# A change to a kernel

A Trainium2 kernel in raw Bass. Each change is traced through the code before it is run; then its result is given, and at the end why.

## The inputs

From the reference program:

~~~python
D_MODEL = 1024
BATCH = 1
SEQ = 512
DEPTH = 2
GRID_W = 64
N_HEADS = 16
N_KV_HEADS = 4
HEAD_DIM = D_MODEL // N_HEADS
GROUP = N_HEADS // N_KV_HEADS
Q_BLOCK = 128
ROPE_THETA = 10000.0
ATTN_QKV = N_HEADS * HEAD_DIM + 2 * N_KV_HEADS * HEAD_DIM
GLA_HEADS = 4
GLA_DK = D_MODEL // 2 // GLA_HEADS
GLA_DV = D_MODEL // GLA_HEADS
GLA_QK = GLA_HEADS * GLA_DK
GLA_V = GLA_HEADS * GLA_DV
GATE_RANK = 16
GATE_TAU = 16.0
GLA_CHUNK = 64
GLA_IN = 2 * GLA_QK + 2 * GLA_V + 2 * GATE_RANK
D_FF = 4 * D_MODEL
N_MIXERS = 2
N_ATTN = (DEPTH + 1) // 2
N_GLA = DEPTH // 2
EPS = 1e-6
DEPTH_2 = 1
CHUNK = 64
HEAD_DIM_2 = 64
A_HEADS = 4
A_LEFT_CHUNKS = 8
A_MAX_REL = 128
B_HEADS = 4
C_HEADS = 4
IDX_HEADS = 4
IDX_DIM = 64
TOPK_MAX = 256
N_BRANCH = 3
MIX_W = 256
D_FF_2 = 2816
CONV_W = 3
NEG = -1e30
N_IN = sum(COL_SIZES)
_drawn_inputs = setup_inputs
def setup_inputs(seed=0):
    out = dict(first_inputs(seed))
    for name, value in second_inputs(seed + 1).items():
        if name != "x":
            out[name + "_2"] = value
    return out
def setup_inputs(seed=0):
    import zlib
    import numpy as np
    out = dict(_drawn_inputs(seed))
    spreads = {}
    factors = {'attn_q_norm': 5.477,
     'attn_k_norm': 5.869,
     'b_ada_2': 2.711,
     'b_gate_2': 27.701,
     'rel_table_2': 4.588,
     'conv_b_2': 8.0,
     'gla_b_gate': 2.755}
    for name, (base, spread) in spreads.items():
        noise = np.random.default_rng([zlib.crc32(name.encode()), seed]).standard_normal(out[name].shape)
        drawn = base * np.exp(spread * noise) if base else spread * noise
        out[name] = __import__('jax').numpy.asarray(drawn.astype(out[name].dtype))
    for name, factor in factors.items():
        out[name] = (out[name] * factor).astype(out[name].dtype)
    return out
~~~

## The kernel

This version passes the check below. Parts that the changes do not touch are left out, as marked.

~~~python
from contextlib import ExitStack
import numpy as np
import concourse.bass as bass
import concourse.mybir as mybir
F32 = mybir.dt.float32
F32R = mybir.dt.float32r
ALU = mybir.AluOpType
ACT = mybir.ActivationFunctionType
AX = mybir.AxisListType.X
P = 128
S = 512
D = 1024
KT = D // P
TT = S // P
# ... lines 15 to 19 left out
MLP_UNITS = D_FF // 256
# ... lines 21 to 29 left out
N_QKV, N_PROJ, N_MLP, N_GLA, N_MIX, N_GATE = 6, 4, 2 * MLP_UNITS, 13, 10, 16
N_FFN = 3 * FFN_UNITS
B_QKV = 0
B_WO0 = B_QKV + N_QKV
B_MLP0 = B_WO0 + N_PROJ
# ... lines 35 to 44 left out
PRM = {}
# ... lines 46 to 52 left out
IDENT, HALVES, ROT_A, ROT_B, CAUSAL, ADMIT = (P * i for i in range(6))
RESET = 6 * P
N_CON = RESET + S
def build(nc, xT_d, wb_d, ada_d, prm_d, con_d, rope_d, gup_d, rel_d, sel_d, out_d):
    with ExitStack() as ctx:
        def sb(name, shape, dt=F32, scope=ctx):
            return scope.enter_context(nc.sbuf_tensor(name, shape, dt))
        def sem(name):
            return ctx.enter_context(nc.semaphore(name))
        x = sb("x", [P, KT, S])
        h_hi = sb("h_hi", [P, KT, S], F32R)
        h_lo = sb("h_lo", [P, KT, S], F32R)
# ... lines 65 to 70 left out
        modT = sb("modT", [P, 48])
        gain2 = sb("gain2", [P, 4, KT])
        sq = sb("sq", [P, 2, 1024])
        rstd = sb("rstd", [P, S])
        cact = sb("cact", [P, KT])
        identr = sb("identr", [P, P], F32R)
        ps = ctx.enter_context(nc.psum_tensor("ps", [P, 8, S], F32))
        trow = sq[:].rearrange("p a (b s) -> p (a b) s", s=S)
        def pc(name, i=0, n=1):
            return prm[:, PRM[name] + i:PRM[name] + i + n]
        def mat(at):
            return con[:, at:at + P]
        def scoped(specs):
            with ExitStack() as scope:
                return {n: sb(n, s, d, scope) for n, s, d in specs}
# ... lines 86 to 101 stand in the diff
        with ExitStack() as scope:
            gl = {n: sb(n, s, F32, scope) for n, s in [
                ("g_q", [P, 2, GLA_H, S]), ("g_k", [P, 2, GLA_H, S]), ("g_v", [P, TT, D]), ("g_r", [P, KT, S]),
                ("g_a", [P, 2, TT, P]), ("g_dec", [P, 2, GLA_H, NCH]), ("g_tot", [P, GLA_H, NCH])]}
            with ExitStack() as s2:
                gl.update({n: sb(n, s, F32, s2) for n, s in [
                    ("g_x", [P, GLA_H, S]), ("g_t", [P, GLA_H, S]), ("g_z", [32, S]), ("g_up", [32, 2, S])]})
            with ExitStack() as s2:
                gl.update({n: sb(n, s, F32, s2) for n, s in [
                    ("g_s", [P, 2, NCH, GLA_DV]), ("g_kd", [P, 2, S]), ("g_kt", [P, 2, TT, P])]})
        with ExitStack() as scope:
            mx = {n: sb(n, s, d, scope) for n, s, d in [("x_yhi", [P, 6, S], F32R), ("x_ylo", [P, 6, S], F32R)]}
            with ExitStack() as s2:
                mx.update({n: sb(n, s, d, s2) for n, s, d in [
# ... lines 116 to 143 left out
        x_in = [sem(f"x_in{c}") for c in range(4)]
        prm_in, con_in, rope_in, rope2_in, gup_in = map(sem, ("prm_in", "con_in", "rope_in", "rope2_in", "gup_in"))
        ones_set, ident_set = sem("ones_set"), sem("ident_set")
        w_in = [sem("w_in0"), sem("w_in1")]
        hi_done, split_done = sem("hi_done"), sem("split_done")
        block_done = sem("block_done")
        n_sq, n_ssq, n_std = sem("n_sq"), sem("n_ssq"), sem("n_std")
        n_row, n_hi, n_app = sem("n_row"), sem("n_hi"), sem("n_app")
        chain = sem("dve_chain")
        achain = sem("act_chain")
        out_st = sem("out_st")
# ... lines 155 to 163 left out
        def split_hi(act, b, slot):
            act.wait_ge(w_in[slot], _land(b, slot))
            if not (isinstance(b, int) and b < 2):
                act.wait_ge(block_done, b - 1)
            act.activation(w_hi[:, slot], w_raw[:, slot], ACT.Copy).then_inc(hi_done, 1)
        def _land(b, slot):
            return 16 * (b // 2 + 1) if isinstance(b, int) else (b - slot) * 8 + 16
        def split_lo(dve, b, slot):
            dve.wait_ge(hi_done, b + 1)
            dve.tensor_tensor(w_lo[:, slot], w_raw[:, slot], w_hi[:, slot].bitcast(F32), ALU.subtract).then_inc(split_done, 1)
        def quarter_hi(act, b, slot, i):
            if i == 0:
                act.wait_ge(w_in[slot], _land(b, slot))
                act.wait_ge(block_done, b - 1)
            w = slice(512 * i, 512 * i + 512)
            ins = act.activation(w_hi[:, slot, w], w_raw[:, slot, w], ACT.Copy)
            if i == 3:
                ins.then_inc(hi_done, 1)
        def quarter_lo(dve, b, slot, i):
            if i == 0:
                dve.wait_ge(hi_done, b + 1)
            w = slice(512 * i, 512 * i + 512)
            ins = dve.tensor_tensor(w_lo[:, slot, w], w_raw[:, slot, w], w_hi[:, slot, w].bitcast(F32), ALU.subtract)
            if i == 3:
                ins.then_inc(split_done, 1)
        def next_hi(act, b, slot):
            if not (isinstance(b, int) and b >= N_BLOCKS):
                split_hi(act, b, slot)
        def next_lo(dve, b, slot):
            if not (isinstance(b, int) and b >= N_BLOCKS):
                split_lo(dve, b, slot)
        def three(pe, out, w, h, start, stop):
            pe.matmul(out, w[0], h[0], start=start, stop=False)
            pe.matmul(out, w[0], h[1], start=False, stop=False)
            return pe.matmul(out, w[1], h[0], start=False, stop=stop)
        def wtile(slot, at):
            return w_hi[:, slot, at:at + P], w_lo[:, slot, at:at + P]
        def pe_block(pe, b, slot, hh, pair, rows=None, ntiles=2, each=None, tiles=range(KT)):
            pe.wait_ge(split_done, b + 1)
            for k in tiles:
                if rows is not None:
                    pe.wait_ge(n_app, rows + k + 1)
                if each is not None:
                    each(k)
                for n in range(ntiles):
                    last = three(pe, ps[:, 2 * pair + n, :], wtile(slot, k * 256 + n * P),
                                 (hh[0][:, k, :], hh[1][:, k, :]), k == 0, k == KT - 1)
            return last.then_inc(block_done, 1) if KT - 1 in tiles else last
        def pe_token_block(pe, b, slot, pair, width=256, count=True, after=None):
            pe.wait_ge(split_done, b + 1)
            for t in range(TT):
                out = ps[:, 2 * pair + t // 2, (t % 2) * 256:(t % 2) * 256 + width]
                for k in range(KT):
                    rows = slice(t * P, (t + 1) * P)
                    w = slice(k * 256, k * 256 + width)
                    pe.matmul(out, h_hi[:, k, rows], w_hi[:, slot, w], start=k == 0, stop=False)
                    pe.matmul(out, h_lo[:, k, rows], w_hi[:, slot, w], start=False, stop=False)
                    last = pe.matmul(out, h_hi[:, k, rows], w_lo[:, slot, w], start=False, stop=k == KT - 1)
                if after is not None and t < TT - 1:
                    after(t)
            return last.then_inc(block_done, 1) if count else last
        def pair_(i):
            return ps[:, 2 * i:2 * i + 2, :]
        HH = (h_hi, h_lo)
# ... lines 228 to 257 left out
        def dve_norm_h(dve, n, m, gain, shift=None):
            dve_rstd(dve, n)
            for k in range(KT + 1):
                if k < KT:
                    if k >= 4:
                        dve.wait_ge(n_app, 8 * n + k - 3)
                    dve.scalar_tensor_tensor(out=trow[:, k % 4], in0=x[:, k, :], scalar=gain[:, k:k + 1], in1=rstd[:],
                                             op0=ALU.mult, op1=ALU.mult).then_inc(n_row, 1)
                if k >= 1:
# ... lines 267 to 269 left out
                    hi = h_hi[:, i, :].bitcast(F32)
                    if shift is None:
                        dve.tensor_tensor(h_lo[:, i, :], trow[:, i % 4], hi, ALU.subtract).then_inc(n_app, 1)
                    else:
                        dve.scalar_tensor_tensor(out=h_lo[:, i, :], in0=trow[:, i % 4], scalar=shift[:, i:i + 1], in1=hi,
                                                 op0=ALU.add, op1=ALU.subtract).then_inc(n_app, 1)
        def dve_norm_x(dve, n, gain):
            dve_rstd(dve, n)
            for k in range(KT):
                dve.scalar_tensor_tensor(out=x[:, k, :], in0=x[:, k, :], scalar=gain[:, k:k + 1], in1=rstd[:],
                                         op0=ALU.mult, op1=ALU.mult).then_inc(n_app, 1)
        def dve_norm_add(dve, n, gain):
            dve_rstd(dve, n)
            for k in range(KT + 1):
                if k < KT:
                    if k >= 4:
                        dve.wait_ge(n_app, 8 * n + k - 3)
                    dve.scalar_tensor_tensor(out=trow[:, k % 4], in0=y[:, k, :], scalar=gain[:, k:k + 1], in1=rstd[:],
                                             op0=ALU.mult, op1=ALU.mult).then_inc(y_row, 1)
                if k >= 1:
                    i = k - 1
                    dve.wait_ge(y_row, 8 * ynorms[n] + i + 1)
                    dve.tensor_tensor(x[:, i, :], x[:, i, :], trow[:, i % 4], ALU.add).then_inc(n_app, 1)
        y_row = sem("y_row")
        ynorms = {6: 0, 8: 1}
        proj_ev = sem("proj_ev")
        def proj_pair(i, j):
            return 3 if i < 2 and j == 0 else j % 2
        def pe_proj(pe, i, b0, hh, n, bank, each, tiles=range(KT)):
# ... lines 299 to 315 left out
        def dve_proj(dve, i, b0, dst, add):
            for j in range(4):
                b = b0 + j
                dve.wait_ge(block_done, b + 1)
                d = dst[:, 2 * j:2 * j + 2, :]
                if add:
                    dve.tensor_tensor(d, d, pair_(proj_pair(i, j)), ALU.add).then_inc(proj_ev, 1)
                else:
                    dve.tensor_copy(d, pair_(proj_pair(i, j))).then_inc(proj_ev, 1)
                if j < 3:
                    next_lo(dve, b + 2, b % 2)
        class Attention:
            def __init__(self, name, heads, causal, wide, nmax, total, rinv, ph, pl, th, tl):
                self.heads, self.causal, self.wide = heads, causal, wide
                self.nmax, self.total, self.rinv, self.ph, self.pl, self.th, self.tl = nmax, total, rinv, ph, pl, th, tl
                self.n = TT * heads
                self.S, self.top, self.exp, self.ri, self.hi, self.lo, self.T, self.th_c, self.tl_c, self.PV, self.oh, self.ol = (
                    sem(name + k) for k in ("_scores", "_max", "_exp", "_rinv", "_p_hi", "_p_lo", "_turned", "_t_hi", "_t_lo", "_pv", "_o_hi", "_o_lo"))
            def part(self, ap, u):
                n = self.tiles(u) * P
                return ap[:, u % 2 * 3 * P:u % 2 * 3 * P + n] if self.causal else ap[:, u % 2, 0:n]
            def tiles(self, u):
                return u % TT + 1 if self.causal else TT
# ... lines 339 to 341 left out
        def turned_places(A, th, u):
            qt, n = u % TT, A.tiles(u)
            if A.wide:
                return [(th[:, (u // TT) % 2, :, qt * P:(qt + 1) * P], 0, n)]
            if qt < 2:
                return [(th[:, (0, P)[qt]:(P, 3 * P)[qt]].rearrange("p (c q) -> p c q", q=P), 0, n)]
            body = th[:, 3 * P:9 * P].rearrange("p (c q) -> p c q", q=2 * P)[:, :, (qt - 2) * P:(qt - 1) * P]
            return [(body, 0, 3)] + ([(th[:, 9 * P:10 * P].rearrange("p (c q) -> p c q", q=P), 3, 1)] if qt == 3 else [])
        def wait_turned(engine, A, u):
            head, qt = divmod(u, TT)
            if A.wide and qt == 0 and head >= 2:
                engine.wait_ge(A.PV, TT * (head - 1))
            if A.causal and head >= 1:
                engine.wait_ge(A.PV, 2 * head + qt // 2 - 1)
        def pe_attend(pe, A, u0, u1, operands, values_of, first, second=None, third=None, fill=None):
            def scores(u):
                head, qt = divmod(u, TT)
# ... lines 359 to 365 stand in the diff
                three(pe, ps[:, 6 + u % 2, 0:nk], (qh[r, q], ql[r, q]), (kh[r, 0:nk], kl[r, 0:nk]), True, True).then_inc(A.S, 1)
            def turn(u):
                pe.wait_ge(A.lo, u + 1)
                if u >= 2:
                    pe.wait_ge(A.th_c, u - 1)
                    pe.wait_ge(A.tl_c, u - 1)
                for src, bank in ((A.ph, 2), (A.pl, 4)):
                    for c in range(A.tiles(u)):
                        w = slice(c * P, (c + 1) * P)
                        last = pe.transpose(ps[:, bank + u % 2, w].bitcast(F32R), A.part(src, u)[:, w], identr[:])
                last.then_inc(A.T, 1)
            def values(u):
                head, c = divmod(u, TT)
                if u == u0 + (0 if A.wide else 1) and third is not None:
                    third()
                if c < 2 and head >= 2:
                    pe.wait_ge(A.ol, head - 1)
                if A.wide:
                    if c == 0:
                        pe.wait_ge(A.th_c, TT * head + TT)
                        pe.wait_ge(A.tl_c, TT * head + TT)
                    last = three(pe, ps[:, head % 2, :], values_of(head, c), (A.th[:, head % 2, c, :], A.tl[:, head % 2, c, :]),
                                 c == 0, c == TT - 1)
                else:
                    pe.wait_ge(A.th_c, u + 1)
                    pe.wait_ge(A.tl_c, u + 1)
                    for k in range(c + 1):
                        at, n = pair_block(c // 2, k)
                        last = three(pe, ps[:, head % 2, (c + 1) * P - n:(c + 1) * P], values_of(head, k),
                                     (A.th[:, at:at + n], A.tl[:, at:at + n]), k == 0, k == c)
                last.then_inc(A.PV, 1)
# ... lines 397 to 408 left out
        def act_attend(act, A, u0, u1, source, dst, beside=None):
            def probs(u):
                act.wait_ge(A.top, u + 1)
                if u >= 3 and not A.causal:
                    act.wait_ge(A.lo, u - 2)
                n = A.tiles(u) * P
                act.activation(p_s[:, u % 3, 0:n], source(u), ACT.Exp, bias=A.nmax[:, u:u + 1],
                               accum_out=A.total[:, u:u + 1]).then_inc(A.exp, 1)
            def hi(u):
# ... lines 418 to 421 left out
                act.activation(A.part(A.ph, u), p_s[:, u % 3, 0:n], ACT.Copy, scale=A.rinv[:, u:u + 1]).then_inc(A.hi, 1)
            def turned(u):
                act.wait_ge(A.T, u + 1)
                wait_turned(act, A, u)
                src = ps[:, 2 + u % 2, :].rearrange("p (c q) -> p c q", q=P)
                for dst_, c, n in turned_places(A, A.th, u):
                    ins = act.activation(dst_, src[:, c:c + n, :], ACT.Copy)
                ins.then_inc(A.th_c, 1)
                if A.causal:
                    src = ps[:, 4 + u % 2, :].rearrange("p (c q) -> p c q", q=P)
                    for dst_, c, n in turned_places(A, A.tl, u):
                        ins = act.activation(dst_, src[:, c:c + n, :], ACT.Copy)
                    ins.then_inc(A.tl_c, 1)
            def out(head):
                r = slice(64 * (head % 2), 64 * (head % 2) + 64)
                act.wait_ge(A.PV, (TT if A.wide else 2) * (head + 1))
                act.activation(dst(head)[0][r], ps[r, head % 2, :], ACT.Copy).then_inc(A.oh, 1)
# ... lines 439 to 450 left out
        def dve_attend(dve, A, u0, u1, top, dst, beside=None):
            def rinv(u):
                dve.wait_ge(A.exp, u + 1)
                dve.reciprocal(A.rinv[:, u:u + 1], A.total[:, u:u + 1]).then_inc(A.ri, 1)
            def lo(u):
                dve.wait_ge(A.hi, u + 1)
# ... lines 457 to 460 left out
                dve.scalar_tensor_tensor(out=A.part(A.pl, u), in0=p_s[:, u % 3, 0:n], scalar=A.rinv[:, u:u + 1],
                                         in1=A.part(A.ph, u).bitcast(F32), op0=ALU.mult, op1=ALU.subtract).then_inc(A.lo, 1)
            def turned(u):
                if A.causal:
                    return
                dve.wait_ge(A.T, u + 1)
                wait_turned(dve, A, u)
                src = ps[:, 4 + u % 2, :].rearrange("p (c q) -> p c q", q=P)
                for dst_, c, n in turned_places(A, A.tl, u):
                    ins = dve.tensor_copy(dst_, src[:, c:c + n, :])
                ins.then_inc(A.tl_c, 1)
            def out(head):
                r = slice(64 * (head % 2), 64 * (head % 2) + 64)
                dve.wait_ge(A.oh, head + 1)
                hi, low = dst(head)
                dve.tensor_tensor(low[r], ps[r, head % 2, :], hi[r].bitcast(F32), ALU.subtract).then_inc(A.ol, 1)
            lag = 10 if A.wide else 7
            for s in range(u0, u1 + lag):
                if u0 <= s - 2 < u1:
                    lo(s - 2)
                if u0 <= s - 1 < u1:
                    rinv(s - 1)
                if s < u1:
                    top(s)
                if u0 <= s - 4 < u1:
                    turned(s - 4)
                if u0 <= s - lag < u1 and (s - lag) % TT == TT - 1:
# ... lines 488 to 498 stand in the diff
                if a == 0:
                    pe.wait_ge(con_in, 16)
                pe.wait_ge(a_raw, a + 1)
                if a >= 1:
                    pe.wait_ge(a_rows, a)
                for i in range(2):
                    pe.matmul(ps[:, 4 + i, :], mat(HALVES), at_["a_sq"][:, a % 2, i * S:(i + 1) * S], start=True, stop=True)
                for i in range(2):
                    last = pe.matmul(ps[:, 6 + i, :], mat(ROT_A), at_["a_g"][:, a % 2, i * S:(i + 1) * S], start=True, stop=True)
                last.then_inc(a_aux, 1)
            for j in range(N_QKV):
                b = B_QKV + j
# ... lines 511 to 533 stand in the diff
                act.wait_ge(a_aux, a + 1)
                if a >= 1:
                    act.wait_ge(a_rows, a)
                alink(act, act.activation(two(at_["a_rs"][:]), ps[:, 4:6, :], ACT.Ln, bias=pc("eps"), scale=1.0 / HD))
                act.activation(at_["a_rs"][:], at_["a_rs"][:], ACT.Exp, scale=-0.5).then_inc(a_rs, 1)
# ... lines 539 to 566 stand in the diff
                dve.wait_ge(a_aux, a + 1)
# ... lines 568 to 574 stand in the diff
                    ins = dve.tensor_tensor(at_["a_rot"][:, i * S:(i + 1) * S], ps[:, 6 + i, :], at_["a_sin"][:], ALU.mult)
                link(dve, ins)
                link(dve, dve.tensor_tensor(at_["a_rot"][:], at_["a_rot"][:], at_["a_g"][:, a % 2], ALU.add))
                dve.wait_ge(a_rs, a + 1)
# ... lines 579 to 604 stand in the diff
            if not (isinstance(u, int) and u < 2):
                pe.wait_ge(m_relu, c - 1)
            pe_block(pe, b, slot, HH, par, rows=rows)
        def mlp_out(pe, i, u, par, b, slot, after=None):
            c = MLP_UNITS * i + u
            pe.wait_ge(m_lo, c + 1)
            pe.wait_ge(split_done, b + 1)
            for q in range(4):
                if not (isinstance(u, int) and u == 0 and q < 2):
                    pe.wait_ge(m_add, 4 * c + q - 1)
                for k in range(2):
                    for n in range(2):
                        last = three(pe, ps[:, 4 + 2 * (q % 2) + n, :], wtile(slot, k * 1024 + (2 * q + n) * P),
                                     (ml["m_hi"][:, par, k, :], ml["m_lo"][:, par, k, :]), k == 0, k == 1)
                last.then_inc(m_out if q < 3 else block_done, 1)
                if after is not None:
                    after(q)
        def mlp_pe(pe, i, b0, n, after_norm=None):
            mlp_in(pe, i, 0, 0, b0, b0 % 2, rows=8 * (n - 1))
            def turn(it):
                for d in (1, 2):
                    mlp_in(pe, i, it * 2 + d, d % 2, it * 4 + (b0 + 2 * d - 1), (b0 + 1) % 2)
                    mlp_out(pe, i, it * 2 + (d - 1), (d - 1) % 2, it * 4 + (b0 + 2 * d), b0 % 2)
# ... lines 628 to 633 left out
            def after(q):
# ... lines 635 to 639 left out
        def mlp_act_in(act, i, u, par, b, slot, more=True):
            c = MLP_UNITS * i + u
            act.wait_ge(block_done, b + 1)
            if not (isinstance(u, int) and i == 0 and u < 2):
                act.wait_ge(m_lo, c - 1)
            act.activation(ml["m_r"][:, par].rearrange("p (a s) -> p a s", a=2), pair_(par), ACT.Relu).then_inc(m_relu, 1)
            split_hi(act, b + 2, slot)
            act.wait_ge(m_sq, c + 1)
            act.activation(ml["m_hi"][:, par], ml["m_r"][:, par].rearrange("p (a s) -> p a s", a=2), ACT.Copy).then_inc(m_hi, 1)
            if more:
                split_hi(act, b + 3, 1 - slot)
        def mlp_act(act, i, b0, n):
            mlp_act_in(act, i, 0, 0, b0, b0 % 2, more=False)
            def turn(it):
                for d in (1, 2):
                    mlp_act_in(act, i, it * 2 + d, d % 2, it * 4 + (b0 + 2 * d - 1), (b0 + 1) % 2)
# ... lines 656 to 664 left out
        def mlp_dve_add(dve, i, u, q, b):
# ... lines 666 to 668 left out
            else:
                dve.wait_ge(block_done, b + 1)
# ... lines 671 to 673 left out
            dve.tensor_tensor(xd, xd, pair_(2 + q % 2), ALU.add).then_inc(m_add, 1)
        def mlp_dve_in(dve, i, u, par, b, slot, prev=True):
# ... lines 676 to 678 left out
            dve.tensor_tensor(r, r, r, ALU.mult).then_inc(m_sq, 1)
# ... lines 680 to 685 left out
            dve.tensor_tensor(ml["m_lo"][:, par], r.rearrange("p (a s) -> p a s", a=2), ml["m_hi"][:, par].bitcast(F32),
                              ALU.subtract).then_inc(m_lo, 1)
# ... lines 688 to 691 left out
        def mlp_dve(dve, i, b0):
            mlp_dve_in(dve, i, 0, 0, b0, b0 % 2, prev=False)
            def turn(it):
                for d in (1, 2):
                    mlp_dve_in(dve, i, it * 2 + d, d % 2, it * 4 + (b0 + 2 * d - 1), (b0 + 1) % 2)
# ... lines 697 to 704 left out
        g_ev, g_ev2, g_log, g_xr, g_x2, g_b, g_e1, g_e2, g_qk = map(sem, (
# ... lines 706 to 798 left out
        def gla_act(act, b0):
# ... lines 800 to 817 left out
            def turned(h):
                for d in range(2):
                    act.wait_ge(g_kT, 2 * h + d + 1)
                    if h >= 1:
                        act.wait_ge(g_ckv, 4 * h)
                    act.activation(gl["g_kt"][:, d], ps[:, half_of(h) + 2 * d + 1, :].rearrange("p (t k) -> p t k", t=TT), ACT.Copy).then_inc(g_kc, 1)
# ... lines 824 to 866 left out
        def gla_dve(dve, b0):
# ... lines 868 to 941 left out
            def root(h):
                dve.wait_ge(g_rt, h + 1)
                for i in range(2):
                    if h == 0 and i == 0:
                        dve.wait_ge(n_app, 24)
                    ins = dve.scalar_tensor_tensor(out=sq[:, 1, i * S:(i + 1) * S], in0=ps[:, half_of(h) + i, :], scalar=pc("out_g", i),
                                                   in1=rstd[:], op0=ALU.mult, op1=ALU.mult)
                ins.then_inc(g_or, 1)
# ... lines 950 to 1020 left out
        X = Attention("x", 12, True, False, mx["x_nmax"], mx["x_sum"], mx["x_rinv"], mx["x_ph"], mx["x_pl"], mx["x_th"], mx["x_tl"])
# ... lines 1022 to 1157 left out
        def mix_dve(dve, b0):
            def tokens(i, n0, n1):
                return pair_(i).rearrange("p a (b n) -> p (a b) n", n=256)[:, :, n0:n1]
            def rope(a):
# ... lines 1162 to 1171 left out
                dst = mx["x_qi"][:] if a == 1 else two(mx["x_rot"][:])
                dve.tensor_tensor(dst, two(mx["x_rot"][:]), two(mx["x_g"][:]), ALU.add).then_inc(x_rot, 1)
                dve.wait_ge(x_rot, a + 1)
                if a != 1:
# ... lines 1176 to 1178 left out
                    hi, lo, n = (mx["c_kh"], mx["c_kl"], 1) if a == 0 else (mx["c_qh"], mx["c_ql"], 2)
# ... lines 1180 to 1194 left out
            def top_k(r0, r1):
                for r in range(r0, r1):
                    at = [0, 0]
# ... lines 1198 to 1209 left out
            def top(u):
                head, qt = divmod(u, TT)
# ... lines 1212 to 1314 left out
        def merge_act(act, b0):
            for p in range(4):
                for br in range(3):
# ... lines 1318 to 1321 left out
                    for n in range(2):
                        ins = act.activation(mx["x_gate"][:, br, n * S:(n + 1) * S], ps[:, 2 * gate_pair(p, br) + n, :], ACT.Sigmoid,
                                             bias=pc("b_gate", 8 * br + 2 * p + n))
# ... lines 1325 to 1358 left out
        def ffn_up(pe, u, b, slot, rows=None):
# ... lines 1360 to 1363 left out
        def ffn_down(pe, u, b, slot, after=None):
# ... lines 1365 to 1380 left out
        def ffn_pe(pe, b0, n):
# ... lines 1382 to 1391 left out
            ffn_down(pe, FFN_UNITS - 1, b0 + 3 * FFN_UNITS - 1, (b0 + 3 * FFN_UNITS - 1) % 2,
                     after=lambda q: pe_ssq(pe, n, q - 2, 2) if q >= 2 else None)
            pe_ssq(pe, n, 2, 2)
            pe_ssq(pe, n, 3, 2)
        def ffn_act(act, b0, n):
            def unit(u, b, d, first=False, last=False):
# ... lines 1398 to 1403 left out
                for i in range(2):
                    ins = act.activation(ff["f_c"][:, p_, i * S:(i + 1) * S], ps[:, i, :], ACT.Identity,
                                         bias=ff["f_prm"][:, p_, 4 * i + 3:4 * i + 4], scale=ff["f_prm"][:, p_, 4 * i + 2:4 * i + 3])
# ... lines 1407 to 1425 left out
        def ffn_dve(dve, b0):
            def params(u, d):
                at = PRM["conv"]
                src = prm[:, at + 8 * u:at + 8 * u + 8] if isinstance(u, int) else prm[:, bass.ds(u * 8 + at, 8)]
                dve.tensor_scalar(ff["f_prm"][:, d % 2, :], src, 1.0, None, ALU.mult).then_inc(f_pr, 1)
            def add(u, q, b):
# ... lines 1432 to 1438 left out
                dve.tensor_tensor(yd, yd, pair_(2 + q % 2), ALU.add).then_inc(f_add, 1)
            def unit(u, b, d, first=False, last=False):
# ... lines 1441 to 1454 left out
                dve.wait_ge(block_done, b + 2)
# ... lines 1456 to 1458 left out
                dve.tensor_tensor(two(ff["f_r"][:, p_]), two(ff["f_c"][:, p_]), pair_(1), ALU.mult).then_inc(f_gm, 1)
# ... lines 1460 to 1466 left out
                dve.tensor_tensor(ff["f_lo"][:, p_], two(ff["f_r"][:, p_]), ff["f_hi"][:, p_].bitcast(F32), ALU.subtract).then_inc(f_ls, 1)
# ... lines 1468 to 1495 left out
def program(nc, block, e):
# ... lines 1497 to 1500 left out
    def _(sp):
# ... lines 1502 to 1508 left out
        sp.dma_start(e["at_"]["a_cos"][:], e["rope_d"][0]).then_inc(e["rope_in"], 16)
        sp.dma_start(e["at_"]["a_sin"][:], e["rope_d"][1]).then_inc(e["rope_in"], 16)
# ... lines 1511 to 1529 left out
        sp.dma_start(e["mx"]["x_bias"][:], e["rel_d"]).then_inc(e["bias_in"], 16)
        sp.dma_start(e["con"][0:4, RESET:RESET + 4 * P], e["sel_d"]).then_inc(e["sel_in"], 16)
        loads(B_MIX + 2, B_FFN + 2)
        loads(B_FFN + 2, N_BLOCKS)
        od = out_d.rearrange("(k p) s -> p k s", p=P)
        for j in range(4):
            sp.wait_ge(e["n_app"], 8 * 8 + 2 * j + 2)
            sp.dma_start(od[:, 2 * j:2 * j + 2, :], x[:, 2 * j:2 * j + 2, :]).then_inc(e["out_st"], 16)
        sp.wait_ge(e["out_st"], 64)
# ... lines 1539 to 1545 stand in the diff
        e["ada_pool"](pool, 1)
    @block.scalar
    def _(act):
        act.wait_ge(e["prm_in"], 16)
        act.activation(e["cact"][:], e["pc"]("c", 0, 8), ACT.Silu).then_inc(e["c_set"], 1)
        act.preload_act_table_set("natural_log_exp_and_others")
        for j in range(4):
            act.wait_ge(e["x_in"][j], 16)
# ... lines 1554 to 1558 left out
        e["act_proj"](act, 0, B_WO0, 1, x, 6)
# ... lines 1560 to 1581 left out
    def _(dve):
# ... lines 1583 to 1588 left out
        dve.tensor_copy(e["identr"][:], e["mat"](IDENT)).then_inc(e["ident_set"], 1)
# ... lines 1590 to 1606 left out
        e["dve_proj"](dve, 2, B_WOUT, e["y"], False)
        e["dve_norm_add"](dve, 6, e["gain2"][:, 1])
        e["split_lo"](dve, B_FFN + 1, (B_FFN + 1) % 2)
        e["dve_norm_h"](dve, 7, 5, e["gain2"][:, 2], shift(1))
        e["ffn_dve"](dve, B_FFN)
        e["dve_norm_add"](dve, 8, e["gain2"][:, 3])
    @block.tensor
    def _(pe):
# ... lines 1615 to 1621 stand in the diff
        e["pe_proj"](pe, 1, B_WO1, e["HH"], 3, 6, lambda k: pe.wait_ge(e["g_ol"], k + 1))
        e["mlp_pe"](pe, 1, B_MLP1, 4)
        e["ada_pe"](pe, 1)
        e["pe_sums"](pe, 5, 2)
        e["mix_pe"](pe, B_MIX)
        e["merge_pe"](pe, B_GATE)
        pe.wait_ge(e["t_use"], 12)
        e["pe_proj"](pe, 2, B_WOUT, (e["mx"]["x_mhi"], e["mx"]["x_mlo"]), 6, 6, lambda k: pe.wait_ge(e["t_lo"], k // 2 + 1))
        e["pe_sums"](pe, 7, 2)
        e["ffn_pe"](pe, B_FFN, 8)
def pack_block(w):
    return w.reshape(KT, P, 256).transpose(1, 0, 2).reshape(P, 2048)
# ... lines 1634 to 1639 left out
def weight_blocks(i):
    out = []
    cols = lambda w, order=None: [pack_block(w[:, 256 * j:256 * j + 256]) for j in range(w.shape[1] // 256)]
# ... lines 1643 to 1695 left out
    for at, half in ((ROT_A, 16), (ROT_B, 32)):
# ... lines 1697 to 1705 left out
def rope_tables():
# ... lines 1707 to 1709 left out
    inv = theta ** (-np.arange(0, 32, 2, dtype=f) / f(32))
# ... lines 1711 to 1740 left out
~~~

## The check

Each version is built for the chip and then run in the instruction-level simulator with its race detector on. The run must end, and the outputs must be finite and agree with the reference within bounds. A version can fail by a data race, a semaphore race, a deadlock, NaN or inf, wrong values, a read of memory that it has not written, or a refusal by the build. The simulator fills memory that was never written with NaN and refuses most reads of bytes that still belong to an earlier tile.

## Change 1, to the kernel above

~~~diff
--- before.py
+++ after.py
@@ -86,16 +86,14 @@
         p_s = trow[:, 0:3]
         with ExitStack() as scope:
             at_ = {n: sb(n, s, d, scope) for n, s, d in [
-                ("a_kh", [P, 2, S], F32R), ("a_kl", [P, 2, S], F32R), ("a_qh", [P, 8, S], F32R), ("a_ql", [P, 8, S], F32R),
-                ("a_vh", [P, TT, 256], F32R), ("a_vl", [P, TT, 256], F32R),
-                ("a_ph", [P, 2, S], F32R), ("a_pl", [P, 2, S], F32R),
-                ("a_nmax", [P, 64], F32), ("a_sum", [P, 64], F32), ("a_rinv", [P, 64], F32)]}
+                ("a_q2", [P, 16, S], F32R), ("a_kh", [P, 4, S], F32R), ("a_kl", [P, 4, S], F32R),
+                ("a_vh", [P, TT, 4, P], F32R), ("a_vl", [P, TT, 4, P], F32R), ("a_nmax", [P, 64], F32)]}
             with ExitStack() as s2:
                 at_.update({n: sb(n, s, F32, s2) for n, s in [
                     ("a_sq", [P, 2, 1024]), ("a_g", [P, 2, 1024]), ("a_rs", [P, 1024]), ("a_rot", [P, 1024]),
                     ("a_cos", [P, S]), ("a_sin", [P, S])]})
             with ExitStack() as s2:
-                at_.update({n: sb(n, s, F32R, s2) for n, s in [("a_th", [P, 2, TT, S]), ("a_tl", [P, 2, TT, S])]})
+                at_.update({n: sb(n, s, F32, s2) for n, s in [("a_o", [P, 2, S]), ("a_inv", [P, S])]})
         ml = scoped([
             ("m_hi", [P, 2, 2, S], F32R), ("m_lo", [P, 2, 2, S], F32R), ("m_r", [P, 2, 1024], F32),
             ("ada_w", [P, 2, 2048], F32), ("ada_t", [P, 2, 256], F32), ("ada_acc", [P, HALF_ADA, 256], F32)])
@@ -359,7 +357,7 @@
                 if u == u0:
                     first()
                 if u >= 2:
-                    pe.wait_ge(A.exp if not A.causal else A.top, u - 1)
+                    pe.wait_ge(A.top, u - 1)
                 r = slice(64 * (head % 2), 64 * (head % 2) + 64)
                 qh, ql, kh, kl = operands(head)
                 q, nk = slice(qt * P, (qt + 1) * P), A.tiles(u) * P
@@ -488,11 +486,25 @@
                     out((s - lag) // TT)
                 if beside is not None:
                     beside(s)
-        A1 = Attention("a", 16, False, True, at_["a_nmax"], at_["a_sum"], at_["a_rinv"], at_["a_ph"], at_["a_pl"], at_["a_th"], at_["a_tl"])
-        a_v_hi, a_v_lo, a_raw, a_aux, a_rs, a_rows, a_qhi, a_ready = map(sem, (
-            "a_v_hi", "a_v_lo", "a_raw", "a_aux", "a_rs_s", "a_rows", "a_qhi", "a_ready"))
+        a_raw, a_aux, a_rs, a_rows, a_qhi, a_ready, a_vset, a_v_hi, a_v_lo, a_dup = map(sem, (
+            "a_raw", "a_aux", "a_rs_s", "a_rows", "a_qhi", "a_ready", "a_vset", "a_v_hi", "a_v_lo", "a_dup"))
+        a_S, a_top, a_exp, a_T, a_th, a_tl, a_PV, a_ln, a_inv_s, a_on, a_oh, a_ol = map(sem, (
+            "a_scores", "a_max", "a_exp", "a_turned", "a_t_hi", "a_t_lo", "a_pv", "a_ln", "a_inv_s", "a_o_norm", "a_o_hi", "a_o_lo"))
         V_BLOCK = N_QKV - 1
         two = lambda ap: ap.rearrange("p (a s) -> p a s", a=2)
+        NU = 4 * 16
+        a_q2 = at_["a_q2"][:].rearrange("p (t r) s -> p t r s", r=2)
+        a_out = (a_q2[:, :, 0, :], a_q2[:, :, 1, :])
+        own = (slice(0, 64), slice(64, P))
+        A_LAG = 8
+        def a_pair(j):
+            return pair_((j + 1) % 2)
+        def kv_heads(name, r):
+            return at_[name][:].rearrange("p (g r) s -> p g r s", r=2)[:, :, r, :]
+        def v_heads(name, r):
+            return at_[name][:].rearrange("p t (g r) n -> p t g r n", r=2)[:, :, :, r, 64 * r:64 * r + 64]
+        def v_tokens(r):
+            return ps[:, 0:2, :].rearrange("p a (b g r d) -> p (a b) g r d", b=2, g=2, r=2)[:, :, :, r, :]
         def attn_pe(pe):
             def aux(j):
                 a = j
@@ -511,23 +523,59 @@
                 if j >= 2:
                     pe.wait_ge(a_raw, j - 1)
                 if j == V_BLOCK:
-                    pe_token_block(pe, b, b % 2, j % 2)
+                    pe_token_block(pe, b, b % 2, (j + 1) % 2, after=lambda t: aux(j - 1) if t == 1 else None)
                 else:
-                    pe_block(pe, b, b % 2, HH, j % 2, rows=0 if j == 0 else None)
-                if j >= 1:
-                    aux(j - 1)
-            pe.wait_ge(ident_set, 1)
-            pe.wait_ge(a_v_lo, 1)
-            pe.wait_ge(a_rows, V_BLOCK)
-            def operands(h):
-                if h == 4:
+                    pe_block(pe, b, b % 2, HH, (j + 1) % 2, rows=0 if j == 0 else None)
+                    if j >= 1:
+                        aux(j - 1)
+            def scores(u):
+                h, qt = divmod(u, TT)
+                if u == 0:
+                    pe.wait_ge(a_rs, V_BLOCK)
+                    pe.wait_ge(a_rows, V_BLOCK)
+                    pe.wait_ge(a_dup, 64)
+                    pe.wait_ge(a_ready, 2)
+                if u == 4 * TT:
                     pe.wait_ge(a_ready, V_BLOCK)
-                return at_["a_qh"][:, h // 2], at_["a_ql"][:, h // 2], at_["a_kh"][:, h // 8], at_["a_kl"][:, h // 8]
-            def project():
-                pe_block(pe, B_WO0, B_WO0 % 2, HH, proj_pair(0, 0), each=lambda k: pe.wait_ge(A1.ol, 2 * k + 2), tiles=range(KT - 1))
-            pe_attend(pe, A1, 0, A1.n, operands,
-                      lambda h, c: (at_["a_vh"][:, c, P * (h // 8):P * (h // 8) + P], at_["a_vl"][:, c, P * (h // 8):P * (h // 8) + P]),
-                      first=lambda: pe.wait_ge(a_ready, 2), fill=project)
+                if u >= 4:
+                    pe.wait_ge(a_exp, u - 3)
+                kv = 2 * (h // 8) + h % 2
+                q = at_["a_q2"][:, h, qt * P:(qt + 1) * P]
+                pe.matmul(ps[:, 4 + u % 4, :], q, at_["a_kh"][:, kv, :], start=True, stop=False)
+                pe.matmul(ps[:, 4 + u % 4, :], q, at_["a_kl"][:, kv, :], start=False, stop=True).then_inc(a_S, 1)
+            def turn(u):
+                pe.wait_ge(a_exp, u + 1)
+                if u >= 2:
+                    pe.wait_ge(a_tl, u - 1)
+                for c in range(TT):
+                    w = slice(c * P, (c + 1) * P)
+                    last = pe.transpose(ps[:, 2 + u % 2, w], trow[:, u % 4, w], mat(IDENT))
+                last.then_inc(a_T, 1)
+            def values(u):
+                h, c = divmod(u, TT)
+                if u == 0:
+                    pe.wait_ge(a_v_lo, 1)
+                if c == 0:
+                    pe.wait_ge(a_tl, TT * h + TT)
+                    if h >= 2:
+                        pe.wait_ge(a_on, h - 1)
+                kv = 2 * (h // 8) + h % 2
+                half = slice(TT * (h % 2), TT * (h % 2) + TT)
+                three(pe, ps[:, h % 2, :], (at_["a_vh"][:, c, kv, :], at_["a_vl"][:, c, kv, :]),
+                      (h_hi[:, half, :][:, c, :], h_lo[:, half, :][:, c, :]), c == 0, c == TT - 1).then_inc(a_PV, 1)
+            def project(tiles):
+                pe_block(pe, B_WO0, B_WO0 % 2, a_out, proj_pair(0, 0), each=lambda k: pe.wait_ge(a_ol, k + 1), tiles=tiles)
+            for s in range(NU + A_LAG):
+                if s < NU:
+                    scores(s)
+                if s == NU + 3:
+                    pe.wait_ge(a_exp, NU)
+                    project(range(2))
+                if s >= A_LAG:
+                    values(s - A_LAG)
+                if 0 <= s - 3 < NU:
+                    turn(s - 3)
+            project(range(2, KT - 1))
         def attn_act(act):
             def root(j):
                 a = j
@@ -539,28 +587,64 @@
             def q_hi(j):
                 a = j
                 act.wait_ge(a_rows, a + 1)
-                dst = at_["a_kh"][:] if a == 0 else at_["a_qh"][:, 2 * a - 2:2 * a]
-                act.activation(dst, two(at_["a_rot"][:]), ACT.Copy).then_inc(a_qhi, 1)
-            for j in range(N_QKV):
+                for r in range(2):
+                    dst = kv_heads("a_kh", r)[own[r]] if a == 0 else a_q2[own[r], 2 * a - 2:2 * a, r, :]
+                    act.activation(dst, two(at_["a_rot"][own[r]]), ACT.Copy).then_inc(a_qhi, 1)
+            def take_v():
+                act.wait_ge(block_done, B_QKV + V_BLOCK + 1)
+                act.wait_ge(a_vset, 2)
+                for r in range(2):
+                    act.activation(v_heads("a_vh", r), v_tokens(r), ACT.Copy).then_inc(a_v_hi, 1)
+            for j in range(V_BLOCK):
                 b = B_QKV + j
                 act.wait_ge(block_done, b + 1)
-                if j == V_BLOCK:
-                    act.activation(at_["a_vh"][:], ps[:, 2:4, :].rearrange("p a (b n) -> p (a b) n", n=256), ACT.Copy).then_inc(a_v_hi, 1)
-                else:
-                    a = j
-                    if a >= 2:
-                        act.wait_ge(a_aux, a - 1)
-                        act.wait_ge(a_ready, a - 1)
-                    act.activation(two(at_["a_sq"][:, a % 2]), pair_(j % 2), ACT.Square)
-                    act.activation(two(at_["a_g"][:, a % 2]), pair_(j % 2), ACT.Copy,
-                                   scale=pc("kg" if j == 0 else "qg")).then_inc(a_raw, 1)
-                if j < V_BLOCK:
-                    next_hi(act, b + 2, b % 2)
+                if j >= 2:
+                    act.wait_ge(a_aux, j - 1)
+                    act.wait_ge(a_ready, j - 1)
+                act.activation(two(at_["a_sq"][:, j % 2]), a_pair(j), ACT.Square)
+                act.activation(two(at_["a_g"][:, j % 2]), a_pair(j), ACT.Copy, scale=pc("kg" if j == 0 else "qg")).then_inc(a_raw, 1)
+                next_hi(act, b + 2, b % 2)
                 if j >= 1:
                     root(j - 1)
                     q_hi(j - 1)
-            act_attend(act, A1, 0, A1.n, lambda u: ps[:, 6 + u % 2, :], lambda h: (h_hi[:, h // 2], h_lo[:, h // 2]),
-                       lambda s: quarter_hi(act, B_WO0 + 1, (B_WO0 + 1) % 2, s - 6) if 6 <= s < 10 else None)
+            root(V_BLOCK - 1)
+            q_hi(V_BLOCK - 1)
+            def probs(u):
+                act.wait_ge(a_top, u // 2 + 1)
+                if u >= 4:
+                    act.wait_ge(a_T, u - 3)
+                act.activation(trow[:, u % 4], ps[:, 4 + u % 4, :], ACT.Exp, bias=at_["a_nmax"][:, u:u + 1]).then_inc(a_exp, 1)
+            def turned(u):
+                h, qt = divmod(u, TT)
+                act.wait_ge(a_T, u + 1)
+                if qt == 0 and h >= 2:
+                    act.wait_ge(a_PV, TT * (h - 1))
+                half = slice(TT * (h % 2), TT * (h % 2) + TT)
+                act.activation(h_hi[:, half, qt * P:(qt + 1) * P], ps[:, 2 + u % 2, :].rearrange("p (c q) -> p c q", q=P), ACT.Copy).then_inc(a_th, 1)
+            def inverse(h):
+                act.wait_ge(a_PV, TT * (h + 1))
+                if h >= 2:
+                    act.wait_ge(a_on, h - 1)
+                inv = at_["a_inv"][own[h % 2]]
+                act.activation(inv, ps[own[1 - h % 2], h % 2, :], ACT.Ln).then_inc(a_ln, 1)
+                act.wait_ge(a_ln, h + 1)
+                act.activation(inv, inv, ACT.Exp, scale=-1.0).then_inc(a_inv_s, 1)
+            def out_hi(t):
+                act.wait_ge(a_on, 2 * t + 2)
+                act.activation(a_q2[:, t, 0, :], at_["a_o"][:, t % 2, :], ACT.Copy).then_inc(a_oh, 1)
+            for s in range(NU + 15):
+                if 0 <= s - 4 < NU:
+                    turned(s - 4)
+                if 0 <= s - 2 < NU:
+                    probs(s - 2)
+                if s == 4:
+                    take_v()
+                if s >= 12 and s % TT == 0:
+                    inverse((s - 12) // TT)
+                if s >= 18 and s % 8 == 2:
+                    out_hi((s - 18) // 8)
+                if 6 <= s < 10:
+                    quarter_hi(act, B_WO0 + 1, (B_WO0 + 1) % 2, s - 6)
         def attn_dve(dve):
             def rope(j):
                 a = j
@@ -568,7 +652,7 @@
                 if a == 0:
                     dve.wait_ge(rope_in, 32)
                 if a >= 1:
-                    dve.wait_ge(a_qhi, a)
+                    dve.wait_ge(a_qhi, 2 * a)
                 for i in range(2):
                     g = at_["a_g"][:, a % 2, i * S:(i + 1) * S]
                     dve.tensor_tensor(g, g, at_["a_cos"][:], ALU.mult)
@@ -579,26 +663,65 @@
                 dve.scalar_tensor_tensor(out=at_["a_rot"][:], in0=at_["a_rot"][:], scalar=1.0 if j == 0 else HD ** -0.5,
                                          in1=at_["a_rs"][:], op0=ALU.mult, op1=ALU.mult).then_inc(a_rows, 1)
                 dve.wait_ge(a_rows, a + 1)
-                dve.wait_ge(a_qhi, a + 1)
-                hi = at_["a_kh"][:] if a == 0 else at_["a_qh"][:, 2 * a - 2:2 * a]
-                lo = at_["a_kl"][:] if a == 0 else at_["a_ql"][:, 2 * a - 2:2 * a]
-                dve.tensor_tensor(lo, two(at_["a_rot"][:]), hi.bitcast(F32), ALU.subtract).then_inc(a_ready, 1)
+                for r in range(2):
+                    dve.wait_ge(a_qhi, 2 * a + r + 1)
+                    rot = two(at_["a_rot"][own[r]])
+                    if a == 0:
+                        ins = dve.tensor_tensor(kv_heads("a_kl", r)[own[r]], rot, kv_heads("a_kh", r)[own[r]].bitcast(F32), ALU.subtract)
+                    else:
+                        at = slice(2 * a - 2, 2 * a)
+                        ins = dve.tensor_tensor(a_q2[own[1 - r], at, r, :], rot, a_q2[own[r], at, r, :].bitcast(F32), ALU.subtract)
+                ins.then_inc(a_ready, 1)
                 dve.wait_ge(a_ready, a + 1)
-            for j in range(N_QKV):
-                b = B_QKV + j
-                if j == V_BLOCK:
-                    dve.wait_ge(a_v_hi, 1)
-                    dve.tensor_tensor(at_["a_vl"][:], ps[:, 2:4, :].rearrange("p a (b n) -> p (a b) n", n=256),
-                                      at_["a_vh"][:].bitcast(F32), ALU.subtract).then_inc(a_v_lo, 1)
-                if j < V_BLOCK:
-                    next_lo(dve, b + 2, b % 2)
+            def take_v():
+                dve.wait_ge(a_vset, 2)
+                dve.wait_ge(a_v_hi, 2)
+                for r in range(2):
+                    ins = dve.tensor_tensor(v_heads("a_vl", r), v_tokens(r), v_heads("a_vh", r).bitcast(F32), ALU.subtract)
+                ins.then_inc(a_v_lo, 1)
+            for j in range(V_BLOCK):
+                next_lo(dve, B_QKV + j + 2, (B_QKV + j) % 2)
                 if j >= 1:
                     rope(j - 1)
+            rope(V_BLOCK - 1)
             def top(u):
-                dve.wait_ge(A1.S, u + 1)
-                dve.tensor_reduce(A1.nmax[:, u:u + 1], ps[:, 6 + u % 2, :], AX, ALU.max, negate=True).then_inc(A1.top, 1)
-            dve_attend(dve, A1, 0, A1.n, top, lambda h: (h_hi[:, h // 2], h_lo[:, h // 2]),
-                       lambda s: quarter_lo(dve, B_WO0 + 1, (B_WO0 + 1) % 2, s - 10) if 10 <= s < 14 else None)
+                dve.wait_ge(a_S, u + 2)
+                dve.tensor_reduce(at_["a_nmax"][:, u:u + 2], ps[:, 4 + u % 4:6 + u % 4, :], AX, ALU.max, negate=True).then_inc(a_top, 1)
+            def low(u):
+                h, qt = divmod(u, TT)
+                half = slice(TT * (h % 2), TT * (h % 2) + TT)
+                cols = slice(qt * P, (qt + 1) * P)
+                dve.wait_ge(a_th, u + 1)
+                dve.tensor_tensor(h_lo[:, half, cols], ps[:, 2 + u % 2, :].rearrange("p (c q) -> p c q", q=P),
+                                  h_hi[:, half, cols].bitcast(F32), ALU.subtract).then_inc(a_tl, 1)
+            def normed(h):
+                t, r = divmod(h, 2)
+                dve.wait_ge(a_inv_s, h + 1)
+                if t >= 2:
+                    dve.wait_ge(a_ol, t - 1)
+                dve.tensor_tensor(at_["a_o"][own[r], t % 2, :], ps[own[r], r, :], at_["a_inv"][own[r]], ALU.mult).then_inc(a_on, 1)
+            for s in range(NU + 14):
+                if s >= 2 and s % 2 == 0 and s - 2 < NU:
+                    top(s - 2)
+                if 0 <= s - 4 < NU:
+                    low(s - 4)
+                if s == 4:
+                    take_v()
+                if s >= 13 and s % TT == 1:
+                    normed((s - 13) // TT)
+                if 10 <= s < 14:
+                    quarter_lo(dve, B_WO0 + 1, (B_WO0 + 1) % 2, s - 10)
+        def attn_pool(pool):
+            for r in range(2):
+                pool.memset(at_["a_vh" if r == 0 else "a_vl"][:].bitcast(F32), 1.0 - r).then_inc(a_vset, 1)
+            pool.wait_ge(a_ready, 1)
+            for name in ("a_kh", "a_kl"):
+                for r in range(2):
+                    kv = kv_heads(name, r)
+                    pool.dma_start(kv[own[1 - r]], kv[own[r]]).then_inc(a_dup, 16)
+            for t in range(KT):
+                pool.wait_ge(a_oh, t + 1)
+                pool.tensor_tensor(a_q2[:, t, 1, :], at_["a_o"][:, t % 2, :], a_q2[:, t, 0, :].bitcast(F32), ALU.subtract).then_inc(a_ol, 1)
         m_relu, m_sq, m_hi, m_lo, m_out, m_add = map(sem, ("m_relu", "m_sq", "m_hi_s", "m_lo_s", "m_out", "m_add"))
         def mlp_in(pe, i, u, par, b, slot, rows=None):
             c = MLP_UNITS * i + u
@@ -1539,7 +1662,8 @@
     @block.gpsimd
     def _(pool):
         pool.memset(e["ones"][:], 1.0).then_inc(e["ones_set"], 1)
-        pool.wait_ge(e["A1"].ol, 16)
+        e["attn_pool"](pool)
+        pool.wait_ge(e["block_done"], B_MLP0)
         e["ada_pool"](pool, 0)
         e["gla_pool"](pool)
         pool.wait_ge(e["g_ol"], 8)
@@ -1615,7 +1739,7 @@
         pe.wait_ge(e["ones_set"], 1)
         e["pe_sums"](pe, 0, 2)
         e["attn_pe"](pe)
-        e["pe_proj"](pe, 0, B_WO0, e["HH"], 1, 6, lambda k: pe.wait_ge(e["A1"].ol, 2 * k + 2), tiles=(KT - 1,))
+        e["pe_proj"](pe, 0, B_WO0, e["a_out"], 1, 6, lambda k: pe.wait_ge(e["a_ol"], k + 1), tiles=(KT - 1,))
         e["mlp_pe"](pe, 0, B_MLP0, 2)
         e["ada_pe"](pe, 0)
         e["gla_pe"](pe, B_GLA, 16)
~~~

### Trace

1. Hunks in order.
 - Hunk 1: the `at_` set. `a_q2 [P,16,S]`, `a_kh`/`a_kl [P,4,S]`, `a_vh`/`a_vl [P,TT,4,P]`, `a_nmax`; the second sub-scope becomes `a_o`, `a_inv`.
 - Hunk 2: `scores` in `pe_attend` always waits `A.top`.
 - Hunk 3: `A1` is removed; new semaphores, views, `NU = 4 * 16`, `A_LAG = 8`, `a_pair`, `v_tokens` (banks 0-1).
 - Hunk 4: PE attention. Scores in banks 4-7, transposes in 2-3, values in 0-1, projection in 6-7.
 - Hunk 5: ScalarE: `q_hi`, `take_v`, `probs`, `turned`, `inverse`, `out_hi`, loop `range(NU + 15)`.
 - Hunks 6, 7: VectorE: `rope`, `take_v`, `top`, `low`, `normed`, loop `range(NU + 14)`; new `attn_pool` (memsets, duplicating DMAs, low halves).
 - Hunks 8, 9: the Pool program calls `attn_pool` and waits `block_done`; the last projection tile uses `a_out` and `a_ol`.

2. Space. Old: 4+4+16+16+4+4+4+4+0.75 = 56.75 KiB plus max(28, 32) gives 88.75. New: 32+8+8+8+8+0.25 = 64.25 plus max(28, 6) gives 92.25. The `gl` scope over the same region is 16·4+4+0.375+24 = 92.375 KiB if GLA_H is 4 and NCH is 8, as the input constants give. The new set does not exceed that scope, so the peak need not grow.

3. QKV banks. `a_pair(j)` is banks 2-3 for even j and 0-1 for odd j. V (j=5) goes to 0-1 after `a_raw` ≥ 4, which is the evacuation of j=3. `v_tokens` reads 0:2, so it matches. `aux(4)` runs inside the V block after t=1 and needs `a_raw` 5, from ScalarE's j=4, which depends only on block 4. No cycle there.

4. Operand layout. For r=0, `a_q2[0:64]` holds the high part and `a_q2[64:128]` the low part; r=1 is reversed. `a_kh` and `a_kl` are duplicated into the other half by four Pool DMAs, so K=128 gives (qh+ql)·kh + (qh+ql)·kl. Those DMAs wait `a_ready` ≥ 1, and scores(0) waits `a_dup` ≥ 64, the full count of four. The float32r copies count as casts; the Trainium skill's DMA page permits those from GpSimd only, which is the issuing engine. Does the low write read mixed quadrants? Both inputs start at `own[r]`; only the output moves. No.

5. V halves. The memsets put 1.0 in all of `a_vh` and 0 in `a_vl`; ScalarE and VectorE wait `a_vset` ≥ 2 before filling `64r:64r+64`. Thus partitions `own[r]` receive PV and `own[1-r]` the row sum. `inverse` reads the latter and writes `a_inv[own[r]]`. Every byte is written before use.

6. PSUM sharing in the loop. scores(u) uses bank 4+u%4 after `a_exp` ≥ u-3, which is probs(u-4). top(u) for even u reads two banks after `a_S` ≥ u+2, and probs waits for `a_top`. turn(u) reuses bank 2+u%2 after `a_tl` ≥ u-1; low follows turned through `a_th`. As the Trainium skill's PSUM page warns, reader pairs also collide in a bank; here `a_th` separates them. values(4h) waits `a_on` ≥ h-1, so normed(h-2) has freed bank h%2. These are ordered.

7. SBUF reuse. `trow[:, u%4]` is rewritten after `a_T` ≥ u-3. `h_hi` halves are rewritten after `a_PV` ≥ 4(h-1). `a_o[t%2]` is rewritten after `a_ol` ≥ t-1. out_hi(t) overwrites the queries of heads 2t and 2t+1 only after `a_on` ≥ 2t+2, past their scores. The `ml` overlay is held by `block_done` ≥ B_MLP0, meaning ten blocks done. All closed.

8. Start and middle order, by hand. PE iteration 3: scores(3), turn(0). ScalarE iteration 4: turned(0), then probs(2), which needs top(2) and scores(3). PE iteration 8: values(0) needs `a_tl` 4, from low(3) at VectorE iteration 7, and turn(3) was issued at PE iteration 6. For head h: inverse(h) at ScalarE iteration 4h+12 needs `a_PV` 4h+4, from values(4h+3) at PE iteration 4h+11. The steady state does not lock.

9. PE end. The loop is s = 0..71. values runs for u = 0..63, one `a_PV` increment each, for a final `a_PV` of 64. At s=67 `project(range(2))` waits `a_exp` 64, from probs(63) at ScalarE iteration 65, which is reachable.

10. ScalarE end. TT = 512 // 128 = 4 and NU = 64, so `range(NU + 15)` is s = 0..78. The guard is `if s >= 12 and s % TT == 0: inverse((s - 12) // TT)`, with no upper bound on the head. s=72 gives inverse(15), the last real head, needing `a_PV` 64. Is there another trip? s=76 is inside 0..78 and 76 % 4 = 0, so inverse(16) is issued. Its first line is `act.wait_ge(a_PV, TT * (h + 1))`, which is 68. The only increments of `a_PV` are the 64 of step 9. That wait can never be met.

11. VectorE end. `range(NU + 14)` is 0..77. `s >= 13 and s % TT == 1` admits s=73 (normed(15)) and s=77 (normed(16)). The latter waits `a_inv_s` ≥ 17, produced only by inverse(16), which is stuck. VectorE hangs as well. out_hi stops at s=74 with t=7, so `a_ol` reaches 8 and PE can begin its projection, but the `act_proj` and `dve_proj` work queued behind the stuck waits never starts.

12. Could those extra trips be refused at build? head 16 indexes bank 0 and `a_inv[own[0]]`, both in range, and for normed t%2 = 0. The memset through `.bitcast(F32)` on a float32r tensor is the remaining build doubt, and the printed lines give no rule against it.

13. Weighing. The data flow, banks and reuse hold. The unguarded tail trips at s=76 and s=77 wait for counts that no instruction supplies, on every schedule. The forecast is that the run stops with ScalarE on `a_PV` ≥ 68 and VectorE on `a_inv_s` ≥ 17.

Verdict before the run: it deadlocks (chance of passing: 3 in 100).

### Result

The version deadlocked.

~~~text
DeadlockException: Deadlock detected!
simulate(): machine quiescent with 13 timeline(s) still parked — deadlock:
  The program has branches, so an instruction said to be still to come may never run.
  Core 0: ACT is stuck at I-1822 (EventSemaphore, just before kernel.py:629): a_pv (Sem143) is 64 and must be >= 68. Everything found on this core that adds to it has run; PE I-7053 (Matmult, kernel.py:196) is the last in program order.
  Core 0: PL is stuck at I-272 (EventSemaphore, just before kernel.py:1107): block_done (Sem115) is 8 and must be >= 10. PE I-7199 (Matmult, kernel.py:196) would add 1, but comes 50 instructions after I-7148, where PE is stuck; 87 more instructions would add to it.
  Core 0: SP is stuck at I-13492 (FusedRegOps, just before kernel.py:1636): split_done (Sem114) is 8 and must be >= 9. DVE I-3652 (TensorTensor, kernel.py:171) would add 1, but comes 3 instructions after I-3647, where DVE is stuck; 87 more instructions would add to it.
  Core 0: DVE is stuck at I-3647 (EventSemaphore, just before kernel.py:702): a_inv_s (Sem145) is 16 and must be >= 17. ACT I-1825 (Activation, kernel.py:631) would add 1, but comes 2 instructions after I-1822, where ACT is stuck.
  Core 0: PE is stuck at I-7148 (Matmult, kernel.py:239): n_sq (Sem116) is 4 and must be >= 5. ACT I-1831 (Activation, kernel.py:235) would add 1, but comes 6 instructions after I-1822, where ACT is stuck; 31 more instructions would add to it.
~~~

## Trying a fix

Steps 10 and 11 found this fault: ACT waits for `a_pv` 68 with 64 supplied, and DVE waits for `a_inv_s` 17 with 16. The PL, SP and PE waits follow. Both loops need an upper bound that ends after head 15.

~~~diff
--- before.py
+++ after.py
@@ -640,5 +640,5 @@
                 if s == 4:
                     take_v()
-                if s >= 12 and s % TT == 0:
+                if 12 <= s < NU + 12 and s % TT == 0:
                     inverse((s - 12) // TT)
                 if s >= 18 and s % 8 == 2:
@@ -708,5 +708,5 @@
                 if s == 4:
                     take_v()
-                if s >= 13 and s % TT == 1:
+                if 13 <= s < NU + 13 and s % TT == 1:
                     normed((s - 13) // TT)
                 if 10 <= s < 14:
~~~

With NU = 64 the guards stop before s=76 and s=77, so `inverse` and `normed` run exactly for heads 0 to 15, and `out_hi` keeps its eight calls. ScalarE and VectorE then reach their projection work. No space or semaphore total changes. The remaining risk is a race or a wrong value in the later phases, which the deadlock hid; the orderings checked in steps 6 and 7 make that less likely. Chance of passing: 86 in 100.

The patched version passed the check.

The kernel built and ran to its end without a race, with outputs inside the bounds; it was not run on a chip. The two bounds cure the fault and give up no overlap and no part of the change. "No space or semaphore total changes" is false in its second half: the increments written for `a_ln`, `a_inv_s` and `a_on` fall from 17 to 16 each. Neither hunk was run alone.

## Why change 1 failed

The deciding rule is that a wait for at least a count needs increments that add up to that count and can run without that wait having passed. It is in the code, and the Trainium skill's page on debugging hangs lists unsatisfiable semaphore waits as a cause of hangs. Before the change, `dve_attend` bounded its last stage on both sides: `if u0 <= s - lag < u1 and (s - lag) % TT == TT - 1`. A chip would hang too (not run).

The trace in hindsight. The forecast before the run was right, and steps 10 and 11 decided it.

Three details elsewhere are false, and none of them changes the forecast. Step 3 says that ScalarE's j=4 "depends only on block 4": it also waits for `a_aux` 3 and `a_ready` 3 (`act.wait_ge(a_aux, j - 1)` and `act.wait_ge(a_ready, j - 1)`). Both come from work issued before the V block, so there is still no cycle.

Step 7 says that `out_hi(t)` overwrites the queries of heads 2t and 2t+1. It writes only `a_q2[:, t, 0, :]`, those of head 2t. The Pool `tensor_tensor` into `a_q2[:, t, 1, :]` overwrites those of head 2t+1, after `a_oh` t+1, so it too comes after `a_on` 2t+2.

Step 13 says that no instruction supplies either count. That holds for `a_PV` 68. The 17th increment of `a_inv_s` is in the program, in `inverse(16)`, but behind ScalarE's stuck wait, as step 11 and the message say.

The result settles step 12's doubt: the kernel built, the memset through `.bitcast(F32)` included. The patched version leaves the ordering of steps 3 to 9 unchanged. Step 2 rested on GLA_H and NCH, whose lines are left out.

To carry over. When a loop is rewritten as a lagged software pipeline, run each engine's last trips and check that no stage guard admits a trip past its last item, comparing the final wait value with the total increments supplied. An upper bound in the guard does this; so can the end of the loop, as for `out_hi`, whose guard has no upper bound and which still runs exactly eight times.
